# A change to a kernel

A Trainium2 kernel in raw Bass. Each change is traced through the code before it is run; then its result is given, and at the end why.

## The inputs

From the reference program:

~~~python
D_MODEL = 1024
BATCH = 1
SEQ = 1024
DEPTH = 1
N_BRANCH = 4
BW = 256
EPS = 1e-6
RWKV_HEADS = 4
RWKV_HEAD = BW // RWKV_HEADS
RWKV_DECAY_LORA = 64
RWKV_A_LORA = 64
RWKV_SHIFT_WIDTH = 3 * BW + RWKV_DECAY_LORA + RWKV_A_LORA
RWKV_LN_EPS = 64e-5
HGRN_HEADS = 4
HGRN_EXPAND = BW // HGRN_HEADS
HGRN_VHEAD = BW // HGRN_HEADS
HGRN_CHUNK = 64
RET_HEADS = 4
RET_VHEAD = BW // RET_HEADS
RET_QKHEAD = RET_VHEAD // 2
RET_QK = RET_HEADS * RET_QKHEAD
RET_CHUNK = 128
ROPE_BASE = 10000.0
LRU_BLOCKS = 4
LRU_BLOCK = BW // LRU_BLOCKS
CONV_WIDTH = 4
LRU_C = 8.0
IN_SPLITS = (
    BW, BW, BW, RWKV_DECAY_LORA, RWKV_A_LORA, BW,
    BW, BW, BW, BW,
    RET_QK, RET_QK, BW, BW,
    BW, BW,
    N_BRANCH * D_MODEL,
)
IN_WIDTH = sum(IN_SPLITS)
kernel_name = "hybrid_rwkv7_hgrn2_retnet_rglru_trunk"
~~~

The reference program's inputs, by name, type and shape:

~~~text
x: float32 [1, 1024, 1024]
c: float32 [1, 1024]
norm_g: float32 [1, 1024]
w_mod: float32 [1, 1024, 3072]
b_mod: float32 [1, 3072]
w_in: float32 [1, 1024, 7552]
rwkv_mu: float32 [1, 896]
rwkv_w0: float32 [1, 256]
rwkv_w2: float32 [1, 64, 256]
rwkv_a0: float32 [1, 256]
rwkv_a2: float32 [1, 64, 256]
rwkv_kk: float32 [1, 256]
rwkv_ka: float32 [1, 256]
rwkv_rk: float32 [1, 256]
rwkv_ln_g: float32 [1, 256]
rwkv_ln_b: float32 [1, 256]
hgrn_lb: float32 [1, 256]
hgrn_norm_g: float32 [1, 256]
ret_norm_g: float32 [1, 256]
lru_conv_w: float32 [1, 4, 256]
lru_conv_b: float32 [1, 256]
lru_wa: float32 [1, 4, 64, 64]
lru_ba: float32 [1, 256]
lru_wx: float32 [1, 4, 64, 64]
lru_bx: float32 [1, 256]
lru_lam: float32 [1, 256]
w_branch: float32 [1, 4, 256, 1024]
w_out: float32 [1, 1024, 1024]
final_g: float32 [1024]
~~~

## The kernel

This version passes the check below. Parts that the changes do not touch are left out, as marked.

~~~python
from contextlib import ExitStack
import numpy as np
import concourse.bass as bass
from concourse import mybir
F32 = mybir.dt.float32
F32R = mybir.dt.float32r
ACT = mybir.ActivationFunctionType
ALU = mybir.AluOpType
P = 128
T = 1024
D = 1024
BW = 256
KT = D // P
HALF = 512
NT = T // P
C = 64
RET_SCALE = 32 ** -0.5
EPS = 1e-6
RWKV_LN_EPS = 64e-5
LEVELS = (64, 32, 16, 8, 4, 2, 1)
NLOW = 6
AR, AK, AV, AWA, AG = 0, 2, 4, 6, 7
BQ, BF, BI, BG = 9, 11, 13, 15
CQ, CK, CV, CG = 17, 18, 19, 21
DX, DG = 23, 25
MG = 27
PARAMS = (("c", 8), ("norm_g", 8), ("b_mod", 16), ("mu", 7), ("w0", 2), ("a0", 2), ("kk", 2), ("ka", 2),
          ("rk", 2), ("ln_g", 2), ("ln_b", 2), ("lb", 2), ("hgrn_g", 2), ("ret_g", 2), ("conv_w", 8),
          ("conv_b", 2), ("ba", 2), ("bx", 2), ("lam", 2), ("eps", 1), ("ln_eps", 1), ("gamma_c", 1))
TABLES = (("ident", 128), ("blockones", 128), ("perm", 128), ("xi", 128), ("zeta", 128), ("decay", 512),
          ("low", NLOW * 32), ("m_rwkv", 128), ("lev", 4 * 32), ("up1", 32), ("eye", 32), ("half", 2), ("ret_head", 4))
def columns(fields):
    at, n = {}, 0
    for name, k in fields:
        at[name] = (n, n + k)
        n += k
    return at, n
PCOL, NPAR = columns(PARAMS)
TCOL, NTAB = columns(TABLES)
PROJ = {DX: 0, DX + 1: 1, DG: 2, DG + 1: 3, AR: 8, AR + 1: 9, AK: 10, AK + 1: 11, AV: 12, AV + 1: 13, AWA: 16,
        CQ: 20, CK: 21, CG: 6, CG + 1: 7, CV: 6, CV + 1: 7, BI: 10, BI + 1: 11, BQ: 0, BQ + 1: 1, AG: 2, AG + 1: 3,
        BG: 10, BG + 1: 11}
TIME_MAJOR = {CV: (22, 0), CV + 1: (22, 1), BI: (8, 0), BI + 1: (8, 1)}
GATED = (DG, DG + 1, CG, CG + 1, AG, AG + 1, BG, BG + 1)
BULK_D = [DX, DX + 1, DG, DG + 1]
BULK_A = [AR, AR + 1, AK, AK + 1, AV, AV + 1, AWA]
BULK_C = [CQ, CK, CV, CV + 1, CG, CG + 1]
BULK_B = [BF, BF + 1, AG, AG + 1, BI, BI + 1, BQ, BQ + 1, BG, BG + 1]
FIRST = len(BULK_D)
MERGE_BRANCHES = (3, 2, 0, 1)
MERGE_TILES = [(b, m) for b in MERGE_BRANCHES for m in (4, 5, 6, 7, 2, 3, 0, 1)]
BULK = (BULK_D + BULK_A + BULK_C + [MG + 8 * b + m for b, m in MERGE_TILES[:16]] + BULK_B
        + [MG + 8 * b + m for b, m in MERGE_TILES[16:]])
BULK_AT = {ct: n for n, ct in enumerate(BULK)}
Y_SLOT = {3: 2, 2: 6, 0: 2, 1: 10}
MERGED = 16
Y_HI = {3: 0, 2: 2, 0: 0, 1: 2}
Y_LO_COUNT = {3: (2, 2), 2: (4, 4), 0: (6, 6), 1: (8, 10)}
def build(nc, ins, out_d):
    x_d, w_mod_d, w_in_d, w_branch_d, w_out_d = (ins[n] for n in ("x", "w_mod", "w_in", "w_branch", "w_out"))
    with ExitStack() as ctx:
        def sb(name, shape, dt=F32):
            return ctx.enter_context(nc.sbuf_tensor(name, shape, dt))
        def sem(name):
            return ctx.enter_context(nc.semaphore(name))
        counts = {}
        def after(s):
            counts[s.name] = counts.get(s.name, 0) + 1
            return counts[s.name]
        s_params_landed = sem("params_landed")
        s_x_landed = [sem(f"x_landed{i}") for i in range(8)]
        s_mod_acc = sem("mod_acc")
        s_w_mod_landed = [sem(f"w_mod_landed{i}") for i in range(8)]
        s_w4_ready = sem("w4_ready")
        s_hn_a_ready = sem("hn_a_ready")
        s_tables_landed = sem("tables_landed")
        s_lru_w_zero = sem("lru_w_zero")
        s_lru_w_landed = sem("lru_w_landed")
        s_w_lo_ready = sem("w_lo_ready")
        s_w_landed = [sem(f"w_landed{i}") for i in range(2)]
        s_br_done = sem("br_done")
        s_w_branch_landed = [sem(f"w_branch_landed{i}") for i in range(2)]
        s_y_ready = [sem(f"y_ready{i}") for i in range(4)]
        s_y_hi_ready = sem("y_hi_ready")
        s_y_lo_ready = sem("y_lo_ready")
        s_w_branch_ready = sem("w_branch_ready")
        s_gate_acc = sem("gate_acc")
        s_pool_step = sem("pool_step")
# ... lines 89 to 103 left out
        s_xn_turned = sem("xn_turned")
        s_ones_ready = sem("ones_ready")
        s_mod_done = sem("mod_done")
        s_mod_read = sem("mod_read")
# ... lines 108 to 166 left out
        s_cond_ready = sem("cond_ready")
# ... lines 168 to 214 left out
        slots = sb("slots", [P, 24, T])
# ... lines 216 to 223 left out
        bank = [ctx.enter_context(nc.psum_tensor(f"bank{i}", [P, HALF], F32)) for i in range(8)]
        def slot(i):
            return slots[:, i, :]
        def pair(i):
            return slots[:, i:i + 2, :]
        def pc(name, j=0):
            a = PCOL[name][0] + j
            return par[:, a:a + 1]
        def pcs(name):
            a, b = PCOL[name]
            return par[:, a:b]
        def tb(name):
            a, b = TCOL[name]
            return tab[:, a:b]
        def st(a, n):
            return stage[:, a:a + n]
        ident, blockones = tb("ident"), tb("blockones")
        cond, ssq, rs, gs, sh = (small[:, a:a + 8] for a in (0, 8, 16, 24, 32))
# ... lines 242 to 244 left out
        ones = small[:, 70:71]
        e_last = [small[:, 72 + 2 * i:74 + 2 * i] for i in range(2)]
        acc = [slot(i) for i in range(2)]
        w_mod = [slot(2 + i) for i in range(8)]
# ... lines 249 to 268 left out
        def m13(h):
            return m_all[:, h % 2, 0, h // 2, :]
        def m24(h):
            return m_all[:, h % 2, 1, h // 2, :]
        UU = st(3844, 256).rearrange("p (h t) -> p h t", h=4)
        Ud = st(4100, 128).rearrange("p (h t) -> p h t", h=4)
        Td = st(4228, 128).rearrange("p (h t) -> p h t", h=4)
        G = st(4356, 128)
# ... lines 277 to 292 left out
        OUT_W = (12, 13, 14, 15, 8, 9, 0, 1)
        def over(name, at, dt=F32):
            return nc.alloc_sbuf_tensor_at(name, [P, T], dt, offset=at)[:, :]
        row = 4 * T
        def first_w(name, s0):
            return nc.alloc_sbuf_tensor_at(name, [P, 4, 4 * P], F32R, offset=slots_at + row * s0)[:, :, :]
# ... lines 299 to 302 left out
        out_w_lo = [over(f"out_w_lo{k}", slots_at + row * s, F32R) for k, s in enumerate(OUT_W)]
        out_w_hi = [over(f"out_w_hi{k}", (stage_at if k < 4 else slots_at) + row * k, F32R) for k in range(KT)]
        gate_w = [slot(4 + i) for i in range(4)]
        ones2 = st(4 * T, P)
# ... lines 307 to 312 left out
        merged_hi = [hn_hi[:, i, :] for i in range(2)]
        merged_lo = [hn_lo[:, i, :] for i in range(2)]
        xr = [over(f"xr{i}", hn_hi_at + row * (2 + i)) for i in range(4)]
        final_g = over("final_gain", hn_hi_at + row * 6)
        fin_tmp = over("fin_tmp", hn_hi_at + row * 7)
        fin_squares = over("fin_squares", hn_lo_at + row * 2)
        block = ctx.enter_context(nc.Block())
        @block.sync
        def _(sp):
            sp.dma_start(par[:, :], ins["params"]).then_inc(s_params_landed, 16)
            for i in range(NT // 2):
                sp.dma_start(slot(MERGED + i), x_d[0, i * P:(i + 1) * P, :]).then_inc(s_x_landed[i], 16)
            for half in range(2):
                for k in range(KT):
                    if half:
                        sp.wait_ge(s_mod_acc, k + 1 if k < KT - 1 else 9)
                    src = w_mod_d[0, k * P:(k + 1) * P, 0:2 * D].rearrange("p (g c) -> p g c", g=2)
                    sp.dma_start(w_mod[k].rearrange("p (g c) -> p g c", g=2),
                                 src[:, :, half * HALF:(half + 1) * HALF]).then_inc(s_w_mod_landed[k], 16)
                if half:
                    for i in range(NT // 2, NT):
                        sp.dma_start(slot(MERGED + i), x_d[0, i * P:(i + 1) * P, :]).then_inc(s_x_landed[i], 16)
                src = w_in_d[0, half * 512:(half + 1) * 512, DX * P:(DX + 4) * P]
                sp.dma_start(w4_raw[half], src.rearrange("(k p) c -> p k c", p=P)).then_inc(s_w_landed[half], 16)
            merge = 0
            for bi, ct in enumerate(BULK):
                if bi < FIRST:
                    continue
                if bi == FIRST:
                    for src, dst in ((ins["tables"][:, P:], tab[:, P:]), (ins["wa2"], wa2[:, :]),
                                     (ins["reset64"], reset)):
                        sp.dma_start(dst, src).then_inc(s_tables_landed, 16)
                    sp.wait_ge(s_lru_w_zero, 1)
                    for g, name in enumerate(("lru_wa", "lru_wx")):
                        for q in range(4):
                            j, r = q // 2, slice(64 * (q % 2), 64 * (q % 2) + 64)
                            sp.dma_start(lru_w[r, 2 * g + j, r], ins[name][0, q, :, :]).then_inc(
                                s_lru_w_landed, 16)
                for p in range(2):
                    if bi > FIRST:
                        sp.wait_ge(s_w_lo_ready, 2 * (bi - FIRST) + p - 1)
                    else:
                        sp.wait_ge(s_w4_ready, 4 * p + 1)
                    src = w_in_d[0, p * 512:(p + 1) * 512, ct * P:(ct + 1) * P]
                    sp.dma_start(w_raw[p][:, :, :], src.rearrange("(k p) c -> p k c", p=P)).then_inc(
                        s_w_landed[p], 16)
                if ct >= MG:
                    b, m = MERGE_TILES[merge]
                    if merge >= 2:
                        sp.wait_ge(s_br_done, 2 * (merge - 1))
                    src = w_branch_d[0, b, :, m * P:(m + 1) * P]
                    sp.dma_start(w_branch[merge % 2][:, :, :], src.rearrange("(k p) c -> p k c", p=P)).then_inc(
                        s_w_branch_landed[merge % 2], 16)
                    merge += 1
        @block.gpsimd
        def _(pool):
            nc.gpsimd.memset(lru_w[:, :, :], 0.0).then_inc(s_lru_w_zero, 1)
            def split_out_w(k):
                pool.wait_ge(s_x_landed[k], 32)
                if k < 4:
                    pool.wait_ge(s_y_ready[1], 4)
                else:
                    pool.wait_ge(s_gate_acc, 8)
                nc.gpsimd.tensor_copy(out_w_hi[k], out_w_raw[k]).then_inc(s_pool_step, 1)
                pool.wait_ge(s_pool_step, after(s_pool_step))
                nc.gpsimd.tensor_tensor(out_w_lo[k], out_w_raw[k], out_w_hi[k].bitcast(F32), ALU.subtract).then_inc(s_out_w_ready, 1)
            def split_y(b, j, cols, y_hi_count):
                pool.wait_ge(s_y_hi_ready, y_hi_count)
                lo = y_lo[Y_SLOT[b]][:, j, cols]
                nc.gpsimd.tensor_tensor(lo, slot(Y_SLOT[b] + j)[:, cols], y_hi[:, Y_HI[b] + j, cols].bitcast(F32),
                                        ALU.subtract).then_inc(s_y_lo_ready, 1)
            merge = 0
            for p in range(2):
                pool.wait_ge(s_w_landed[p], 16)
                if p:
                    pool.wait_ge(s_mod_acc, 15)
                for q in range(FIRST):
                    cols = slice(q * P, (q + 1) * P)
                    nc.gpsimd.tensor_copy(w4_hi[p][:, :, cols], w4_raw[p][:, :, cols]).then_inc(s_pool_step, 1)
                    pool.wait_ge(s_pool_step, after(s_pool_step))
                    nc.gpsimd.tensor_tensor(w4_lo[p][:, :, cols], w4_raw[p][:, :, cols],
                                            w4_hi[p][:, :, cols].bitcast(F32), ALU.subtract).then_inc(s_w4_ready, 1)
            for u in range(9, 16, 2):
                o = (slice(None), u % 8, slice((u // 8) * HALF, (u // 8 + 1) * HALF))
                pool.wait_ge(s_hn_hi_ready, u + 1)
                pool.wait_ge(s_hn_f32_ready, u - 3)
                nc.gpsimd.tensor_tensor(hn_lo[o], hn_f32[u % 4], hn_hi[o].bitcast(F32), ALU.subtract).then_inc(s_hn_odd_ready, 1)
            for bi in range(FIRST, len(BULK)):
                for p in range(2):
                    pool.wait_ge(s_w_landed[p], 16 * (bi - FIRST + 2))
                    if bi > FIRST:
                        if p == 0:
                            pool.wait_ge(s_w_first_used, bi - FIRST)
                        else:
                            pool.wait_ge(s_proj_done, 2 * bi)
                    nc.gpsimd.tensor_copy(w_hi[p][:, :, :], w_raw[p][:, :, :]).then_inc(s_w_hi_ready, 1)
                    pool.wait_ge(s_w_hi_ready, after(s_w_hi_ready))
                    nc.gpsimd.tensor_tensor(w_lo[p][:, :, :], w_raw[p][:, :, :],
                                            w_hi[p][:, :, :].bitcast(F32), ALU.subtract).then_inc(s_w_lo_ready, 1)
                if BULK[bi] >= MG:
                    b, m = MERGE_TILES[merge]
                    h, z = merge % 2, merge // 2
                    pool.wait_ge(s_w_branch_landed[h], 16 * (z + 1))
                    nc.gpsimd.tensor_copy(w_branch_hi[h][:, :, :], w_branch[h][:, :, :]).then_inc(s_pool_step, 1)
                    pool.wait_ge(s_pool_step, after(s_pool_step))
                    nc.gpsimd.tensor_tensor(w_branch_lo[h][:, :, :], w_branch[h][:, :, :],
                                            w_branch_hi[h][:, :, :].bitcast(F32), ALU.subtract)\
# ... lines 420 to 423 left out
                    elif merge == 24:
                        for q in range(4):
                            split_y(b, q % 2, slice(q // 2 * HALF, (q // 2 + 1) * HALF), 7 + q)
                    merge += 1
                if bi > len(BULK) - KT:
                    split_out_w(bi - (len(BULK) - KT) - 1)
                if BULK_AT[MG + 8 * 3 + 6] <= bi < BULK_AT[MG + 8 * 3 + 6] + 2:
                    j = bi - BULK_AT[MG + 8 * 3 + 6]
                    pool.wait_ge(s_ret_norm_ready, 4 * j + 4)
                    nc.gpsimd.tensor_tensor(slot(18 + j), slot(18 + j), slot(16 + j), ALU.mult).then_inc(s_pool_step, 1)
                    pool.wait_ge(s_pool_step, after(s_pool_step))
                    nc.gpsimd.tensor_scalar(slot(18 + j), slot(18 + j), pc("ret_g", j), None, ALU.mult)\
                        .then_inc(s_pool_step, 1)
                    pool.wait_ge(s_pool_step, after(s_pool_step))
                    pool.wait_ge(s_evac, 2 * (BULK_AT[CG] + j + 1))
                    nc.gpsimd.tensor_tensor(slot(6 + j), slot(18 + j), slot(6 + j), ALU.mult).then_inc(s_y_ready[2], 1)
                    pool.wait_ge(s_y_ready[2], j + 1)
                    nc.gpsimd.tensor_copy(y_hi[:, Y_HI[2] + j, :], slot(6 + j)).then_inc(s_y_hi_ready, 1)
                    split_y(2, j, slice(0, T), 3 + j)
            split_out_w(KT - 1)
        @block.tensor
        def _(pe):
            mm = pe.matmul
            state = {"bi": FIRST, "merge": 0, "piece": 0, "turned": 0, "after_merge": False}
            def project(count):
                for _ in range(count):
# ... lines 450 to 452 left out
                    if state["after_merge"]:
                        pe.wait_ge(s_merged, 2 * state["merge"])
                        pe.wait_ge(s_evac, 2 * bi)
                        state["after_merge"] = False
                    elif bi >= 2:
                        pe.wait_ge(s_evac, 2 * bi - 2)
# ... lines 459 to 461 left out
            def turn_tile(ct):
                bi = BULK_AT[ct]
                for n in range(2):
                    pe.wait_ge(s_evac, 2 * bi + n + 1)
                    for i4 in range(4):
                        last = pe.transpose(bank[(0 if bi % 2 == 0 else 2) + n][:, i4 * P:(i4 + 1) * P],
                                            slot(PROJ[ct])[:, n * HALF + i4 * P:n * HALF + (i4 + 1) * P], ident)
                    last.then_inc(s_tm_turned, 1)
                state["turned"] += 1
            def stream(bi, ct, banks, parts=(0, 1, 2, 3), ks=(0, 1, 2, 3)):
                for p in range(2):
                    for n in range(2):
                        if 2 * p + n not in parts:
                            continue
                        if n == 0 and 0 in ks:
                            pe.wait_ge(s_w_lo_ready, 2 * (bi - FIRST) + p + 1)
                        o = bank[banks[n]][:, :]
                        for k4 in ks:
                            k = 4 * p + k4
                            for q, (h, w) in enumerate(((hn_hi, w_hi), (hn_lo, w_hi), (hn_hi, w_lo))):
                                last = mm(o, w[p][:, k4, :], h[:, k, n * HALF:(n + 1) * HALF],
                                          start=(p == 0 and k4 == 0 and q == 0), stop=(p == 1 and k4 == 3 and q == 2))
                        if 3 not in ks:
                            continue
                        if p == 1:
                            last.then_inc(s_proj_done, 1)
                        elif n == 1:
                            last.then_inc(s_w_first_used, 1)
                if 3 in parts and 3 in ks:
                    state["bi"] += 1
            def project_part(part):
                bi = state["bi"]
                if part == 0:
                    pe.wait_ge(s_evac, 2 * bi - 2)
                    if BULK[bi - 2] in TIME_MAJOR:
                        pe.wait_ge(s_tm_ready, 2 * state["turned"])
                stream(bi, BULK[bi], (0, 1) if bi % 2 == 0 else (2, 3), (part,))
            def fill(count):
                for _ in range(count):
                    merge_piece(state["piece"] % 10)
                    state["piece"] += 1
            def merge_piece(piece):
# ... lines 504 to 514 left out
                if mi:
                    pe.wait_ge(s_merged, 2 * mi - 1 + n)
                hi, lo = y_hi[:, Y_HI[b]:Y_HI[b] + 2, n * HALF:(n + 1) * HALF], y_lo[y][:, :, n * HALF:(n + 1) * HALF]
                w_h, w_l = w_branch_hi[mi % 2], w_branch_lo[mi % 2]
                for k in range(2):
                    for q, (w, h) in enumerate(((w_h, hi), (w_h, lo), (w_l, hi))):
                        last = mm(bank[2 + n][:, :], w[:, k, :], h[:, k, :], start=(k == 0 and q == 0),
                                  stop=(k == 1 and q == 2))
                last.then_inc(s_br_done, 1)
                if n == 1:
                    state["merge"] += 1
                    state["after_merge"] = True
            def turn_x(u):
                n, k = u // 8, u % 8
                if 4 <= u < 8:
                    pe.wait_ge(s_hn_a_ready, u - 3)
                elif u >= 8:
                    pe.wait_ge(s_hn_f32_ready, u - 7)
                    pe.wait_ge(s_hn_hi_ready, u - 3)
                if u == 8:
                    pe.wait_ge(s_xn_ready, 8)
                for i4 in range(4):
                    last = pe.transpose(bank[4 + u % 4][:, i4 * P:(i4 + 1) * P],
                                        slot(MERGED + 4 * n + i4)[:, k * P:(k + 1) * P], ident)
                last.then_inc(s_xn_turned, 1)
            def modulation(half, o):
                for m in range(8):
                    if m % 4 == 0:
                        pe.wait_ge(s_mod_acc, 9 * half + 8 + m // 4)
                    last = mm(o[:, m:m + 1], acc[half][:, m * P:(m + 1) * P], ones, start=True, stop=True)
                last.then_inc(s_mod_done, 1)
            def hn_tile(u):
                if u < 8:
                    pe.wait_ge(s_hn_even_ready, u + 1)
                elif u % 2 == 0:
                    pe.wait_ge(s_hn_even_ready, 8 + (u - 8) // 2 + 1)
                else:
                    pe.wait_ge(s_hn_odd_ready, (u - 9) // 2 + 1)
            def first_products(n, k, q):
                p, k4 = k // 4, k % 4
                cols = slice(q * P, (q + 1) * P)
                for z, (h, w) in enumerate(((hn_hi, w4_hi), (hn_lo, w4_hi), (hn_hi, w4_lo))):
                    last = mm(bank[q][:, :], w[p][:, k4, cols], h[:, k, n * HALF:(n + 1) * HALF],
                              start=(k == 0 and z == 0), stop=(k == KT - 1 and z == 2))
                if k == KT - 1:
                    last.then_inc(s_proj_done, 1)
            def warm(count):
                for _ in range(count):
                    mm(bank[0][:, 0:P], ident, ident, start=True, stop=True)
            pe.wait_ge(s_ident_landed, 16)
            pe.wait_ge(s_x_rms, 1)
            warm(20)
            pe.wait_ge(s_xn_ready, 4)
            for u in range(4):
                turn_x(u)
            pe.wait_ge(s_ones_ready, 1)
            modulation(0, bank[3])
            warm(10)
            for k in range(2):
                hn_tile(k)
                for q in range(2):
                    if k == 0:
                        pe.wait_ge(s_w4_ready, q + 1)
                    first_products(0, k, q)
            pe.wait_ge(s_w4_ready, 3)
            for k in range(2):
                first_products(0, k, 2)
            for k in range(2, 4):
                hn_tile(k)
                for q in range(3):
                    first_products(0, k, q)
            for u in range(4, 7):
                turn_x(u)
            pe.wait_ge(s_mod_read, 2)
            pe.wait_ge(s_w4_ready, 4)
            for k in range(4):
                first_products(0, k, 3)
            pe.wait_ge(s_hn_a_ready, 4)
            modulation(1, bank[7])
            pe.wait_ge(s_mod_read, 5)
            turn_x(7)
            for k in range(4, 8):
                hn_tile(k)
                for q in range(2):
                    if k == 4:
                        pe.wait_ge(s_w4_ready, 4 + q + 1)
                    first_products(0, k, q)
            pe.wait_ge(s_w4_ready, 7)
            for k in range(4, 8):
                first_products(0, k, 2)
            for u in range(8, 12):
                turn_x(u)
            pe.wait_ge(s_w4_ready, 8)
            for k in range(4, 8):
# ... lines 609 to 623 left out
            for j in range(2):
                pe.wait_ge(s_conv_ready, j + 1)
                for g in range(2):
                    for n in range(2):
# ... lines 628 to 630 left out
                        if j:
                            pe.wait_ge(s_gates_ready, 2 * g + n + 1)
                        mm(bank[q][:, :], lru_w[:, 2 * g + j, :], slot(4 + j)[:, n * HALF:(n + 1) * HALF],
                           start=True, stop=True).then_inc(s_gates_done, 1)
            project(8)
            project_part(0)
            pe.wait_ge(s_a_tanh, 1)
            for j in range(2):
                for g in range(2):
                    for n in range(2):
# ... lines 641 to 645 left out
                        mm(bank[4 + 2 * g + n][:, :], wa2[r, j * P:(j + 1) * P],
                           slot(16)[r, n * HALF:(n + 1) * HALF], start=True, stop=True).then_inc(s_gates_done, 1)
                project_part(1 + j)
            project_part(3)
            def head_sums(src, turn):
                for j in range(2):
                    pe.wait_ge(s_squares, 2 * turn + j + 1)
                    for n in range(2):
                        mm(bank[4 + 2 * j + n][:, :], blockones,
                           slot(src + j)[:, n * HALF:(n + 1) * HALF], start=True, stop=True).then_inc(s_head_sums, 1)
            pe.wait_ge(s_gates_ready, 16)
            for q in range(2):
                pe.wait_ge(s_evac, 2 * (BULK_AT[CQ + q] + 1))
                for n in range(2):
                    mm(bank[4 + 2 * q + n][:, :], tb("perm"), slot(20 + q)[:, n * HALF:(n + 1) * HALF],
                       start=True, stop=True).then_inc(s_rot_done, 1)
            project(1)
# ... lines 663 to 677 left out
            def ret_scores(i):
                pe.wait_ge(s_ret_q_ready, i + 1)
                if i >= 2:
                    pe.wait_ge(s_ret_p_ready, i - 1)
                mm(bank[5 + i % 2][:, :], slot(21)[:, i * P:(i + 1) * P], ret_q[i % 2], start=True, stop=True).then_inc(s_ret_s_done, 1)
# ... lines 683 to 706 left out
            def turn(o, src):
                return pe.transpose(o, src, ident)
# ... lines 709 to 741 left out
            def each(f):
                for h in range(4):
                    for c in range(2):
                        last = f(h, slice(64 * c, 64 * c + 64), c)
                return last
            def blocks32(f):
                for h in range(4):
                    for q in range(4):
                        last = f(h, slice(32 * q, 32 * q + 32), slice(32 * (q % 2), 32 * (q % 2) + 32),
                                 slice(32 * h, 32 * h + 32), (32 * q, 32 * q))
                return last
# ... lines 753 to 925 left out
            for n in range(2):
                mm(bank[4 + n][:, :], ones2, slot(3)[:, n * HALF:(n + 1) * HALF], start=True, stop=True).then_inc(s_gate_done, 1)
            fill(10)
            def out_products(tt, n, ks):
                for k in ks:
                    for q, (m, w) in enumerate(((merged_hi, out_w_hi), (merged_lo, out_w_hi), (merged_hi, out_w_lo))):
                        last = mm(bank[(2 * tt + n) % 8][:, :], m[tt % 2][:, k * P:(k + 1) * P],
                                  w[k][:, n * HALF:(n + 1) * HALF], start=(k == 2 and q == 0),
                                  stop=(k == 1 and q == 2))
                return last
            pe.wait_ge(s_out_w_ready, KT)
            pe.wait_ge(s_gate_read, 2)
            pe.wait_ge(s_merged, 62)
            pe.wait_ge(s_merged_lo_ready, 1)
            for n in range(2):
                out_products(0, n, range(2, KT))
            pe.wait_ge(s_merged_lo_ready, 2)
            for n in range(2):
# ... lines 944 to 952 left out
        def _(act):
            act.dma_start(ident, ins["tables"][:, 0:P]).then_inc(s_ident_landed, 16)
            def halves(n):
                return slice(n * HALF, (n + 1) * HALF)
            act.wait_ge(s_params_landed, 16)
            nc.scalar.activation(cond, pcs("c"), ACT.Silu).then_inc(s_cond_ready, 1)
            act.wait_ge(s_cond_ready, after(s_cond_ready))
            def squares_of_x(n):
                for i in range(4 * n, 4 * n + 4):
                    act.wait_ge(s_x_landed[i], 16)
                    nc.scalar.activation(scratch, slot(MERGED + i), ACT.Square, accum_out=ssq[:, i:i + 1])\
                        .then_inc(s_squares_step, 1)
                    act.wait_ge(s_squares_step, after(s_squares_step))
                half = slice(4 * n, 4 * n + 4)
                nc.scalar.activation(rs[:, half], ssq[:, half], ACT.Sqrt, scale=1.0 / D, bias=pc("eps"))\
                    .then_inc(s_x_rms, 1)
                act.wait_ge(s_x_rms, after(s_x_rms))
            def normalise_x(n):
                act.wait_ge(s_rs_ready, n + 1)
                for i in range(4 * n, 4 * n + 4):
                    nc.scalar.activation(slot(MERGED + i), slot(MERGED + i), ACT.Copy, scale=rs[:, i:i + 1])\
                        .then_inc(s_xn_ready, 1)
                    act.wait_ge(s_xn_ready, after(s_xn_ready))
            squares_of_x(0)
            normalise_x(0)
            def scaled(o, u):
                act.wait_ge(s_xn_turned, u + 1)
                return nc.scalar.activation(o, bank[4 + u % 4][:, :], ACT.Identity, scale=gs[:, u % 8:u % 8 + 1],
                                            bias=sh[:, u % 8:u % 8 + 1])
            def first_evac(q):
                n, ct = q // FIRST, BULK[q % FIRST]
                act.wait_ge(s_proj_done, q + 1)
                nc.scalar.activation(slot(PROJ[ct])[:, halves(n)], bank[q % FIRST][:, :],
                                     ACT.Silu if ct in GATED else ACT.Copy).then_inc(s_evac, 1)
                act.wait_ge(s_evac, after(s_evac))
            act.wait_ge(s_mod_read, 3)
            for u in range(4):
                scaled(hn_f32[u], u).then_inc(s_hn_a_ready, 1)
                act.wait_ge(s_hn_a_ready, after(s_hn_a_ready))
                nc.scalar.activation(hn_hi[:, u, halves(0)], hn_f32[u], ACT.Copy).then_inc(s_hn_hi_ready, 1)
                act.wait_ge(s_hn_hi_ready, after(s_hn_hi_ready))
            squares_of_x(1)
            act.wait_ge(s_mod_read, 6)
            for u in range(4, 8):
                scaled(hn_hi[:, u, halves(0)], u).then_inc(s_hn_hi_ready, 1)
                act.wait_ge(s_hn_hi_ready, after(s_hn_hi_ready))
            normalise_x(1)
            act.wait_ge(s_mod_done, 2)
            first_evac(0)
            first_evac(1)
            for u in range(8, 16):
                scaled(hn_hi[:, u % 8, halves(1)], u).then_inc(s_hn_hi_ready, 1)
                act.wait_ge(s_hn_hi_ready, after(s_hn_hi_ready))
                if u in (9, 11):
                    first_evac(2 + (u - 9) // 2)
            act.wait_ge(s_params_ready, 1)
            nc.scalar.activation(sc2, sc1, ACT.Exp, scale=-1.0).then_inc(s_params_exp, 1)
            act.wait_ge(s_params_exp, after(s_params_exp))
            act.wait_ge(s_params_ready, 2)
            nc.scalar.activation(lball, sc4, ACT.Exp).then_inc(s_params_exp, 1)
            act.wait_ge(s_params_exp, after(s_params_exp))
            state = {"bi": FIRST, "merge": 0}
# ... lines 1015 to 1030 left out
            def evac_turned(ct, turned):
                bi = BULK_AT[ct]
                s0, j = TIME_MAJOR[ct]
                dst = pair(s0).rearrange("p a t -> p (a t)").rearrange("p (i c) -> p i c", i=NT)
                for n in range(2):
                    act.wait_ge(s_tm_turned, 2 * turned + n + 1)
                    nc.scalar.activation(dst[:, 4 * n:4 * n + 4, j * P:(j + 1) * P],
                                         bank[(0 if bi % 2 == 0 else 2) + n][:, :].rearrange("p (i c) -> p i c", c=P),
                                         ACT.Copy).then_inc(s_tm_ready, 1)
                    act.wait_ge(s_tm_ready, after(s_tm_ready))
            def merge_gate():
                bi, mi = state["bi"], state["merge"]
                for n in range(2):
                    act.wait_ge(s_proj_done, 2 * bi + n + 1)
                    if mi:
                        act.wait_ge(s_merged, 2 * (mi - 1) + n + 1)
                    nc.scalar.activation(sig[n], bank[n][:, :], ACT.Sigmoid).then_inc(s_evac, 1)
                    act.wait_ge(s_evac, after(s_evac))
                state["bi"] += 1
                state["merge"] += 1
# ... lines 1051 to 1074 left out
            evac(1)
            def cast_y(b, j, cols):
                nc.scalar.activation(y_hi[:, Y_HI[b] + j, cols], slot(Y_SLOT[b] + j)[:, cols], ACT.Copy)\
                    .then_inc(s_y_hi_ready, 1)
# ... lines 1079 to 1121 left out
            def squares(src, tmp):
                for j in range(2):
                    nc.scalar.activation(slot(tmp + j), slot(src + j), ACT.Square).then_inc(s_squares, 1)
                    act.wait_ge(s_squares, after(s_squares))
            def roots(tmp, turn, scale, eps):
                for j in range(2):
                    act.wait_ge(s_head_sums, 4 * turn + 2 * j + 2)
                    for n in range(2):
                        nc.scalar.activation(slot(tmp + j)[:, halves(n)], bank[4 + 2 * j + n][:, :],
                                             ACT.Sqrt, scale=scale, bias=pc(eps)).then_inc(s_roots, 1)
                        act.wait_ge(s_roots, after(s_roots))
# ... lines 1133 to 1150 left out
            for i in range(NT):
# ... lines 1152 to 1161 left out
                for b in range(2):
                    nc.scalar.activation(UU[:, :, 32 * b:32 * b + 32], Ud, ACT.Copy,
                                         scale=tb("half")[:, b:b + 1]).then_inc(s_a_uu_ready, 1)
                    act.wait_ge(s_a_uu_ready, after(s_a_uu_ready))
                act.wait_ge(s_a_p_done, i + 1)
# ... lines 1167 to 1265 left out
            for q in range(4):
                act.wait_ge(s_y_ready[1], q + 1)
                cast_y(1, q % 2, halves(q // 2))
            for k in range(KT):
                if k >= 4:
                    act.wait_ge(s_gate_acc, k - 3)
                    merge_gate()
                act.dma_start(gate_w[k % 4], w_mod_d[0, k * P:(k + 1) * P, 2 * D:3 * D]).then_inc(
                    s_w_mod_landed[k % 4], 16)
                act.dma_start(out_w_raw[k], w_out_d[0, k * P:(k + 1) * P, :]).then_inc(s_x_landed[k], 16)
            act.dma_start(slot(2), ins["b_gate"].partition_broadcast(P)).then_inc(s_b_gate_landed, 16)
            for _ in range(4):
                merge_gate()
            act.dma_start(xr[0], x_d[0, 0:P, :]).then_inc(s_xr_landed[0], 16)
            act.dma_start(final_g, ins["final_g"].partition_broadcast(P)).then_inc(s_final_g_landed, 16)
            def split_merged(tt, ks=slice(0, KT)):
                if tt >= 2:
                    act.wait_ge(s_out_done, 2 * (tt - 1))
                nc.scalar.activation(merged_hi[tt % 2].rearrange("p (k t) -> p k t", t=P)[:, ks, :],
                                     slots[:, MERGED + ks.start:MERGED + ks.stop, tt * P:(tt + 1) * P], ACT.Copy)\
                    .then_inc(s_merged_hi_ready, 1)
                act.wait_ge(s_merged_hi_ready, after(s_merged_hi_ready))
            act.wait_ge(s_proj_done, 2 * len(BULK))
            split_merged(0, slice(2, KT))
            act.wait_ge(s_merged, 63)
            split_merged(0, slice(0, 2))
            split_merged(1)
            for i in range(1, 4):
                act.dma_start(xr[i], x_d[0, i * P:(i + 1) * P, :]).then_inc(s_xr_landed[i], 16)
            for tt in range(NT):
                if tt + 2 < NT:
# ... lines 1297 to 1306 left out
                if tt + 4 < NT:
                    act.wait_ge(s_stored[tt % 4], 16)
                    act.dma_start(xr[tt % 4], x_d[0, (tt + 4) * P:(tt + 5) * P, :]).then_inc(
                        s_xr_landed[tt % 4], 16)
            for i in range(4):
                act.wait_ge(s_stored[i], 32)
        @block.vector
        def _(dve):
            def halves(n):
                return slice(n * HALF, (n + 1) * HALF)
            MUL, ADD, SUB, MAX = ALU.mult, ALU.add, ALU.subtract, ALU.max
            nc.vector.memset(ones, 1.0).then_inc(s_ones_ready, 1)
            dve.wait_ge(s_ones_ready, after(s_ones_ready))
            dve.wait_ge(s_params_landed, 16)
            lam = pcs("lam")
            nc.vector.tensor_scalar(sc3, lam, -1.0, None, MUL).then_inc(s_vector_step, 1)
            dve.wait_ge(s_vector_step, after(s_vector_step))
            nc.vector.tensor_tensor(sc1, lam, sc3, MAX).then_inc(s_params_ready, 1)
            dve.wait_ge(s_params_ready, after(s_params_ready))
            lb = pcs("lb")
            nc.vector.tensor_tensor(sc4, lb, lb, SUB).then_inc(s_params_ready, 1)
            dve.wait_ge(s_params_ready, after(s_params_ready))
            dve.wait_ge(s_cond_ready, 1)
            def accumulate(half, k):
                dve.wait_ge(s_w_mod_landed[k], 16 * (half + 1))
                if k == 0:
                    nc.vector.tensor_scalar(acc[half], w_mod[0], cond[:, 0:1], None, MUL).then_inc(s_mod_acc, 1)
                    dve.wait_ge(s_mod_acc, after(s_mod_acc))
                    return
                for cols in ((slice(0, HALF), slice(HALF, T)) if k == KT - 1 else (slice(0, T),)):
                    nc.vector.scalar_tensor_tensor(out=acc[half][:, cols], in0=w_mod[k][:, cols],
                                                   scalar=cond[:, k:k + 1], in1=acc[half][:, cols], op0=MUL,
                                                   op1=ADD).then_inc(s_mod_acc, 1)
                    dve.wait_ge(s_mod_acc, after(s_mod_acc))
            def gains(half, o):
                b_mod, ks = pcs("b_mod"), slice(4 * half, 4 * half + 4)
                dve.wait_ge(s_mod_done, half + 1)
                nc.vector.tensor_tensor(sh[:, ks], o[:, 0:4], b_mod[:, ks], ADD).then_inc(s_mod_read, 1)
                dve.wait_ge(s_mod_read, after(s_mod_read))
                nc.vector.scalar_tensor_tensor(out=gs[:, ks], in0=o[:, 4:8], scalar=1.0,
                                               in1=b_mod[:, 8 + 4 * half:12 + 4 * half], op0=ADD, op1=ADD)\
                    .then_inc(s_mod_read, 1)
                dve.wait_ge(s_mod_read, after(s_mod_read))
                nc.vector.tensor_tensor(gs[:, ks], gs[:, ks], pcs("norm_g")[:, ks], MUL).then_inc(s_mod_read, 1)
                dve.wait_ge(s_mod_read, after(s_mod_read))
            def scaled(u):
                dve.wait_ge(s_hn_hi_ready, u + 1)
                if u >= 12 and u % 2:
                    dve.wait_ge(s_hn_odd_ready, (u - 13) // 2 + 1)
                nc.vector.tensor_scalar(hn_f32[u % 4], bank[4 + u % 4][:, :], gs[:, u % 8:u % 8 + 1],
                                        sh[:, u % 8:u % 8 + 1], MUL, ADD).then_inc(s_hn_f32_ready, 1)
                dve.wait_ge(s_hn_f32_ready, after(s_hn_f32_ready))
            def remainder(u):
                if u < 4:
                    dve.wait_ge(s_hn_hi_ready, u + 1)
                o = (slice(None), u % 8, halves(u // 8))
                nc.vector.tensor_tensor(hn_lo[o], hn_f32[u % 4], hn_hi[o].bitcast(F32), SUB)\
                    .then_inc(s_hn_even_ready, 1)
                dve.wait_ge(s_hn_even_ready, after(s_hn_even_ready))
            def root_inverse(half):
                ks = slice(4 * half, 4 * half + 4)
                dve.wait_ge(s_x_rms, half + 1)
                nc.vector.reciprocal(rs[:, ks], rs[:, ks]).then_inc(s_rs_ready, 1)
                dve.wait_ge(s_rs_ready, after(s_rs_ready))
            for k in range(KT):
                accumulate(0, k)
                if k == 2:
                    root_inverse(0)
            gains(0, bank[3])
            for k in range(KT):
                accumulate(1, k)
                if k < 4:
                    remainder(k)
            gains(1, bank[7])
            for u in range(4, 8):
                scaled(u)
                remainder(u)
                if u == 4:
                    root_inverse(1)
            for u in range(8, 17):
                if u < 16:
                    scaled(u)
                if u % 2 == 1:
                    remainder(u - 1)
            dve.wait_ge(s_params_exp, 1)
            nc.vector.tensor_scalar(sc1, sc2, 2.0, None, ADD).then_inc(s_vector_step, 1)
            dve.wait_ge(s_vector_step, after(s_vector_step))
            nc.vector.reciprocal(sc1, sc1).then_inc(s_vector_step, 1)
            dve.wait_ge(s_vector_step, after(s_vector_step))
            nc.vector.tensor_tensor(sc1, sc1, sc2, MUL).then_inc(s_vector_step, 1)
            dve.wait_ge(s_vector_step, after(s_vector_step))
            nc.vector.tensor_tensor(sc2, sc1, sc1, MUL).then_inc(s_vector_step, 1)
            dve.wait_ge(s_vector_step, after(s_vector_step))
            dve.wait_ge(s_params_exp, 2)
# ... lines 1401 to 1502 left out
            def by_chunk(ap):
                return ap.rearrange("p (i t) -> p i t", t=P)
            def over_chunks(name):
                return tb(name).unsqueeze(1).to_broadcast([P, NT, P])
# ... lines 1507 to 1515 left out
            def ret_mask_q(i):
                q_all = slot(20)[:, i * P:(i + 1) * P].unsqueeze(1).to_broadcast([P, 4, P])
                if i >= 2:
                    dve.wait_ge(s_ret_s_done, i - 1)
                nc.vector.tensor_tensor(ret_q[i % 2], q_all, heads.to_broadcast([P, 4, P]), MUL)\
                    .then_inc(s_ret_q_ready, 1)
                dve.wait_ge(s_ret_q_ready, after(s_ret_q_ready))
# ... lines 1523 to 1556 left out
            def normed(o, tmp, turn, gain, g, final):
                for j in range(2):
                    dve.wait_ge(s_roots, 4 * turn + 2 * j + 2)
                    nc.vector.reciprocal(slot(tmp + j), slot(tmp + j)).then_inc(s_vector_step, 1)
                    dve.wait_ge(s_vector_step, after(s_vector_step))
                    nc.vector.tensor_tensor(slot(o + j), slot(o + j), slot(tmp + j), MUL).then_inc(s_vector_step, 1)
                    dve.wait_ge(s_vector_step, after(s_vector_step))
                    nc.vector.scalar_tensor_tensor(out=slot(g + j), in0=slot(o + j), scalar=pc(gain, j),
                                                   in1=slot(g + j), op0=MUL, op1=MUL).then_inc(final, 1)
                    dve.wait_ge(final, after(final))
# ... lines 1567 to 1588 left out
            def merge():
                merge_half(0)
                merge_half(1)
# ... lines 1592 to 1595 left out
                def four(s):
                    return pair(s)[:, :, tsl].rearrange("p j (c t) -> p j c t", t=C)
                def jc(ap):
                    return ap.rearrange("p (j c) t -> p j c t", c=2)
# ... lines 1600 to 1624 left out
                def heads_of(ap, par):
                    return ap.rearrange("p (j o) t -> p j o t", o=2)[:, :, par, :]
                def small_table(ap, n):
                    return ap.unsqueeze(1).to_broadcast([P, n, 32])
# ... lines 1629 to 1824 left out
            for k in range(KT):
                if k >= 4:
                    merge()
                dve.wait_ge(s_w_mod_landed[k % 4], 32 + 16 * (k // 4 + 1))
                if k == 0:
                    nc.vector.tensor_scalar(slot(3), gate_w[0], cond[:, 0:1], None, MUL).then_inc(s_gate_acc, 1)
                    dve.wait_ge(s_gate_acc, after(s_gate_acc))
                else:
# ... lines 1833 to 1839 left out
            for n in range(2):
# ... lines 1841 to 1843 left out
                dve.wait_ge(s_gate_read, after(s_gate_read))
            def split_merged(tt, ks=slice(0, KT)):
                dve.wait_ge(s_merged_hi_ready, after(s_merged_lo_ready))
                tt_hi = merged_hi[tt % 2].rearrange("p (k t) -> p k t", t=P)[:, ks, :]
                nc.vector.tensor_tensor(merged_lo[tt % 2].rearrange("p (k t) -> p k t", t=P)[:, ks, :],
                                        slots[:, MERGED + ks.start:MERGED + ks.stop, tt * P:(tt + 1) * P],
                                        tt_hi.bitcast(F32), SUB).then_inc(s_merged_lo_ready, 1)
                dve.wait_ge(s_merged_lo_ready, counts[s_merged_lo_ready.name])
# ... lines 1852 to 1876 left out
TAB_DMAS = 48
# ... lines 1878 to 1898 left out
    ks, qs = p[:, None] % 32, np.arange(32)[None]
# ... lines 1900 to 1916 left out
def kernel(**inputs):
# ... lines 1918 to 1920 left out
    consts = shape_tables()
    def cols(v):
        return v.reshape(-1, P).T
    fields = {
# ... lines 1925 to 1941 left out
    ins = {n[3:]: nc.dram_tensor(n, v.shape, F32, kind="ExternalInput").ap() for n, v in arrays.items()}
    out = nc.dram_tensor("out", (1, T, D), F32, kind="ExternalOutput").ap()
# ... lines 1944 to 1947 left out
~~~

## The check

Each version is built for the chip and then run in the instruction-level simulator with its race detector on. The run must end, and the outputs must be finite and agree with the reference within bounds. A version can fail by a data race, a semaphore race, a deadlock, NaN or inf, wrong values, a read of memory that it has not written, or a refusal by the build. The simulator fills memory that was never written with NaN and refuses most reads of bytes that still belong to an earlier tile.

## Change 1, to the kernel above

~~~diff
--- before.py
+++ after.py
@@ -47,6 +47,7 @@
 BULK_C = [CQ, CK, CV, CV + 1, CG, CG + 1]
 BULK_B = [BF, BF + 1, AG, AG + 1, BI, BI + 1, BQ, BQ + 1, BG, BG + 1]
 FIRST = len(BULK_D)
+MOD_DVE = (6, 5)
 MERGE_BRANCHES = (3, 2, 0, 1)
 MERGE_TILES = [(b, m) for b in MERGE_BRANCHES for m in (4, 5, 6, 7, 2, 3, 0, 1)]
 BULK = (BULK_D + BULK_A + BULK_C + [MG + 8 * b + m for b, m in MERGE_TILES[:16]] + BULK_B
@@ -70,6 +71,7 @@
         s_params_landed = sem("params_landed")
         s_x_landed = [sem(f"x_landed{i}") for i in range(8)]
         s_mod_acc = sem("mod_acc")
+        s_mod_pieces = sem("mod_pieces")
         s_w_mod_landed = [sem(f"w_mod_landed{i}") for i in range(8)]
         s_w4_ready = sem("w4_ready")
         s_hn_a_ready = sem("hn_a_ready")
@@ -325,15 +327,17 @@
             for half in range(2):
                 for k in range(KT):
                     if half:
-                        sp.wait_ge(s_mod_acc, k + 1 if k < KT - 1 else 9)
+                        if k < MOD_DVE[0]:
+                            sp.wait_ge(s_mod_acc, k + 1)
+                        else:
+                            sp.wait_ge(s_mod_pieces, 1)
                     src = w_mod_d[0, k * P:(k + 1) * P, 0:2 * D].rearrange("p (g c) -> p g c", g=2)
                     sp.dma_start(w_mod[k].rearrange("p (g c) -> p g c", g=2),
                                  src[:, :, half * HALF:(half + 1) * HALF]).then_inc(s_w_mod_landed[k], 16)
-                if half:
-                    for i in range(NT // 2, NT):
-                        sp.dma_start(slot(MERGED + i), x_d[0, i * P:(i + 1) * P, :]).then_inc(s_x_landed[i], 16)
                 src = w_in_d[0, half * 512:(half + 1) * 512, DX * P:(DX + 4) * P]
                 sp.dma_start(w4_raw[half], src.rearrange("(k p) c -> p k c", p=P)).then_inc(s_w_landed[half], 16)
+            for i in range(NT // 2, NT):
+                sp.dma_start(slot(MERGED + i), x_d[0, i * P:(i + 1) * P, :]).then_inc(s_x_landed[i], 16)
             merge = 0
             for bi, ct in enumerate(BULK):
                 if bi < FIRST:
@@ -385,7 +389,8 @@
             for p in range(2):
                 pool.wait_ge(s_w_landed[p], 16)
                 if p:
-                    pool.wait_ge(s_mod_acc, 15)
+                    pool.wait_ge(s_mod_acc, MOD_DVE[0] + 1 + min(MOD_DVE[1], 6))
+                    pool.wait_ge(s_mod_pieces, 2)
                 for q in range(FIRST):
                     cols = slice(q * P, (q + 1) * P)
                     nc.gpsimd.tensor_copy(w4_hi[p][:, :, cols], w4_raw[p][:, :, cols]).then_inc(s_pool_step, 1)
@@ -537,11 +542,20 @@
                     last = pe.transpose(bank[4 + u % 4][:, i4 * P:(i4 + 1) * P],
                                         slot(MERGED + 4 * n + i4)[:, k * P:(k + 1) * P], ident)
                 last.then_inc(s_xn_turned, 1)
+            def modulation_pieces(half, o):
+                ks = range(MOD_DVE[half], KT)
+                for k in ks:
+                    pe.wait_ge(s_w_mod_landed[k], 16 * (half + 1))
+                    for m in range(8):
+                        last = mm(o[:, m:m + 1], w_mod[k][:, m * P:(m + 1) * P], cond[:, k:k + 1],
+                                  start=(k == ks[0] and m == 0), stop=False, skip_group_check=True)
+                last.then_inc(s_mod_pieces, 1)
             def modulation(half, o):
                 for m in range(8):
                     if m % 4 == 0:
-                        pe.wait_ge(s_mod_acc, 9 * half + 8 + m // 4)
-                    last = mm(o[:, m:m + 1], acc[half][:, m * P:(m + 1) * P], ones, start=True, stop=True)
+                        pe.wait_ge(s_mod_acc, (MOD_DVE[0] + 1) * half + MOD_DVE[half] + m // 4)
+                    last = mm(o[:, m:m + 1], acc[half][:, m * P:(m + 1) * P], ones, start=False, stop=True,
+                              skip_group_check=True)
                 last.then_inc(s_mod_done, 1)
             def hn_tile(u):
                 if u < 8:
@@ -563,13 +577,15 @@
                     mm(bank[0][:, 0:P], ident, ident, start=True, stop=True)
             pe.wait_ge(s_ident_landed, 16)
             pe.wait_ge(s_x_rms, 1)
-            warm(20)
+            warm(16)
+            pe.wait_ge(s_cond_ready, 1)
+            modulation_pieces(0, bank[3])
+            pe.wait_ge(s_ones_ready, 1)
+            modulation(0, bank[3])
             pe.wait_ge(s_xn_ready, 4)
             for u in range(4):
                 turn_x(u)
-            pe.wait_ge(s_ones_ready, 1)
-            modulation(0, bank[3])
-            warm(10)
+            warm(8)
             for k in range(2):
                 hn_tile(k)
                 for q in range(2):
@@ -590,6 +606,7 @@
             for k in range(4):
                 first_products(0, k, 3)
             pe.wait_ge(s_hn_a_ready, 4)
+            modulation_pieces(1, bank[7])
             modulation(1, bank[7])
             pe.wait_ge(s_mod_read, 5)
             turn_x(7)
@@ -991,11 +1008,11 @@
                 act.wait_ge(s_hn_a_ready, after(s_hn_a_ready))
                 nc.scalar.activation(hn_hi[:, u, halves(0)], hn_f32[u], ACT.Copy).then_inc(s_hn_hi_ready, 1)
                 act.wait_ge(s_hn_hi_ready, after(s_hn_hi_ready))
-            squares_of_x(1)
             act.wait_ge(s_mod_read, 6)
             for u in range(4, 8):
                 scaled(hn_hi[:, u, halves(0)], u).then_inc(s_hn_hi_ready, 1)
                 act.wait_ge(s_hn_hi_ready, after(s_hn_hi_ready))
+            squares_of_x(1)
             normalise_x(1)
             act.wait_ge(s_mod_done, 2)
             first_evac(0)
@@ -1333,7 +1350,7 @@
                     nc.vector.tensor_scalar(acc[half], w_mod[0], cond[:, 0:1], None, MUL).then_inc(s_mod_acc, 1)
                     dve.wait_ge(s_mod_acc, after(s_mod_acc))
                     return
-                for cols in ((slice(0, HALF), slice(HALF, T)) if k == KT - 1 else (slice(0, T),)):
+                for cols in ((slice(0, HALF), slice(HALF, T)) if k == MOD_DVE[half] - 1 else (slice(0, T),)):
                     nc.vector.scalar_tensor_tensor(out=acc[half][:, cols], in0=w_mod[k][:, cols],
                                                    scalar=cond[:, k:k + 1], in1=acc[half][:, cols], op0=MUL,
                                                    op1=ADD).then_inc(s_mod_acc, 1)
@@ -1368,12 +1385,12 @@
                 dve.wait_ge(s_x_rms, half + 1)
                 nc.vector.reciprocal(rs[:, ks], rs[:, ks]).then_inc(s_rs_ready, 1)
                 dve.wait_ge(s_rs_ready, after(s_rs_ready))
-            for k in range(KT):
+            for k in range(MOD_DVE[0]):
                 accumulate(0, k)
                 if k == 2:
                     root_inverse(0)
             gains(0, bank[3])
-            for k in range(KT):
+            for k in range(MOD_DVE[1]):
                 accumulate(1, k)
                 if k < 4:
                     remainder(k)
@@ -1381,8 +1398,7 @@
             for u in range(4, 8):
                 scaled(u)
                 remainder(u)
-                if u == 4:
-                    root_inverse(1)
+            root_inverse(1)
             for u in range(8, 17):
                 if u < 16:
                     scaled(u)
~~~

### Trace

1. The hunks in order.
 - `MOD_DVE = (6, 5)`: new constant, the number of k blocks that Vector accumulates per half.
 - `s_mod_pieces`: new semaphore.
 - SP, half 1: the reload of `w_mod[k]` waits `s_mod_acc >= k+1` for k<6, else `s_mod_pieces >= 1`. The x loads for tiles 4..7 (slots 20..23) move after both `w4_raw` loads.
 - Pool, p=1: waits `s_mod_acc >= 6+1+5 = 12` and `s_mod_pieces >= 2`, where it waited 15.
 - PE: `modulation_pieces` reads `w_mod[k]` and `cond` and writes columns 0..7 of `bank[3]` or `bank[7]`. `modulation` changes counts and flags, and the start order and warm counts change.
 - ACT: `squares_of_x(1)` moves after the `scaled` loop for u=4..7.
 - DVE: the split k becomes `MOD_DVE[half] - 1`, the loops shorten, and `root_inverse(1)` moves after the u=4..7 loop.

2. Counts of `s_mod_acc`. Half 0: k=0 gives 1, k=1..4 give 2,3,4,5, and k=5 is the split block: columns 0:512 give 6, columns 512:1024 give 7. Half 1: k=0..3 give 8,9,10,11, and k=4 gives 12 and 13. PE in `modulation(0)` waits 0+6+0=6 and then 7. In `modulation(1)` it waits 7+5=12 and then 13. Columns m=0..3 of `acc` need the first piece, m=4..7 the second. The PE counts fit.

3. SP in half 1, against those counts. k=0 waits 1, when block 0 is read. k=3 waits 4, when block 3 is read. k=4 waits 5, when block 4 is read. k=5 is below `MOD_DVE[0]`, so it executes `sp.wait_ge(s_mod_acc, k + 1)`, that is 6. Does 6 mean that `w_mod[5]` is no longer read? By step 2, 6 is only the first column piece. The second, `nc.vector.scalar_tensor_tensor(out=acc[half][:, cols], in0=w_mod[k][:, cols], ...)` with cols = 512:1024, is issued after DVE's own wait for 6 and finishes with 7.

4. The bytes. `w_mod[5]` is `slot(7)`. The DMA destination is `w_mod[k].rearrange("p (g c) -> p g c", g=2)`, which is all 1024 columns, g=1 being 512:1024. The Vector read of 512:1024 and this DMA write overlap in 128 partitions by 2048 bytes.

5. Can another wait order them? Before the k=5 DMA, SP has waited `s_mod_acc` 1..5 and now 6. No `s_mod_pieces` wait comes before k=6, and `s_mod_pieces` 1 comes from PE after blocks 6 and 7, without regard to Vector's block 5. The DMA starts on SP as soon as 6 arrives; Vector starts its second piece on the same value. They are two successors of one event, with no edge between them. The old code waited 9 for its split block k=7, the count after both pieces. The split moved to k=5 and the special case did not follow. The read and the write are unordered.

6. Half 1 of the same pattern, in Pool. Pool waits 12, which covers k=0..3 and the first columns of k=4; `w_mod[4]` columns 512:1024 (slot 6) are read up to 13. `s_mod_pieces >= 2` comes from PE after blocks 5..7, with PE not waiting for 13. The old 15 = 9+6 covered blocks 0..5 in full. Whether `w4_hi[1]` or `w4_lo[1]` lies on slot 6 is in left-out lines 299 to 302, so this second race stays a possibility only.

7. PSUM flags in `modulation_pieces(0, bank[3])`. k=6, m=0 has start=True and clears the written bits of the whole bank in the quadrants touched. m=1..7 at k=6 find clear bits and overwrite; k=7 and `modulation` with start=False add. The Trainium skill's PSUM page states exactly this: a first flag clears the bank's bits, and later unflagged writes overwrite where the bit is clear. Eight sums on disjoint columns are sound. No other matmul goes to bank 3 in between: the warm ones use bank 0 and `turn_x` uses banks 4..7.

8. Bank 7 in half 1. `turn_x(3)` filled it, and ACT's `scaled(…, 3)` read it before `s_hn_a_ready` 4, which PE awaits before `modulation_pieces(1, bank[7])`. `turn_x(7)` waits `s_mod_read` 5, after `gains(1)` has read `o[:, 4:8]` and `o[:, 0:4]`. Closed by `pe.wait_ge(s_mod_read, 5)`. For bank 3, `first_products(0, k, 3)` comes after `pe.wait_ge(s_mod_read, 2)`, after both reads.

9. New operands. `w_mod[k][:, m*P:(m+1)*P]` is a [128,128] fp32 stationary operand and `cond[:, k:k+1]` a [128,1] moving one, the shape of the existing `ones` product. Writer of `w_mod[k]`: the SP DMA, with `s_w_mod_landed[k]` 16 or 32 awaited. Writer of `cond`: ACT's Silu, with `pe.wait_ge(s_cond_ready, 1)` before the first read. Both are awaited.

10. SP for k=6 and 7 waits `s_mod_pieces` 1, raised by the last matmul of half 0. Matmuls complete in program order, so all the reads of `w_mod[6]` and `w_mod[7]` are done. Vector no longer reads those blocks.

11. Does anything lock? PE's pieces for half 0 need only the first loads, `s_x_rms` 1 and `cond`. `modulation(0)` needs accumulation to 7, which needs landed blocks 0..5 plus `root_inverse(0)` at k=2, fed by `s_x_rms` 1; that comes from ACT and the x loads 0..3. Half 1's pieces need `s_hn_a_ready` 4, from ACT after `s_mod_read` 3. Nothing waits backwards.

12. The moved norm work. ACT's u=4..7 `scaled` need `s_xn_turned` 8, where `turn_x(7)` needs `s_mod_read` 5, raised before Vector's u loop. Then ACT raises `s_x_rms` 2, Vector runs `root_inverse(1)`, and ACT's `normalise_x(1)` waits `s_rs_ready` 2. PE reaches `turn_x(8)` later and waits `s_xn_ready` 8. No cycle. Vector's `scaled(7)` waits `s_hn_hi_ready` 8, which ACT raises before `squares_of_x(1)`, so that order also closes.

13. Weighing. PSUM accumulation, PE counts and the moved waits hold. The fault in steps 3 to 5 is present on every schedule as a missing edge: SP's DMA write of `slot(7)` on `s_mod_acc` 6 against Vector's read of its upper 512 columns, which ends only at 7. It occurs near the start of the kernel, before step 6's possible race. Even if the values survive because the DMA's first byte comes late, the race detector should report it. The forecast is a data race on `w_mod[5]`.

Verdict before the run: it fails with a data race (chance of passing: 4 in 100).

### Result

The version failed with a data race.

~~~text
RaceCondition: Single-core race (core 0)
READ(slots) without proper synchronization with prior op WRITE(slots) that updates w_mod_landed5 to 32, but this READ only waited on w_mod_landed5 >= 16. The prior op is SDMA packets on HWDGE queue of SP (qSPDynamicHW) engines 0,1,2,3,4,5,6,7,8,9,10,11,12,13,14,15 (#19 on engine 0).
Prior Instruction I-111 :  SP DMACopy wait:S[mod_acc]>=6 out=[dt.float32@slots_set+7168:[[24576, 128], [512, 2], [1, 512]]] in=[dt.float32@in_w_mod_set+1966592:[[3072, 128], [1024, 2], [1, 512]]] queue=qSPDynamicHW mode=Copy oob_is_err=True cce_op=AluOpType.bypass single_packet=False ant_dge_precooked=True  update:S[w_mod_landed5]+=16
Current Instruction I-10332 : DVE TensorScalarPtr wait:S[mod_acc]>=6 out=[dt.float32@slots_set+512:[[24576, 128], [1, 512]]] in=[dt.float32@slots_set+7680:[[24576, 128], [1, 512]], dt.float32@small_set+5:[[80, 128], [1, 1]], dt.float32@slots_set+512:[[24576, 128], [1, 512]]] op0=AluOpType.mult reverse0=False op1=AluOpType.add reverse1=False apply_transpose=False is_tensor_scalar_addr=False is_scalar_tensor_tensor=True is_tensor_tensor_scan=False negate_second_output=False  update:S[mod_acc]++1
~~~

## Trying a fix

Steps 3 to 5 found this: I-111 writes `w_mod[5]` at `mod_acc` 6, unordered with I-10332, which reads offset 7680. SP must await 7, the split block's second increment. Step 6's Pool wait of 12 stops equally short of `w_mod[4]`'s last read, so it becomes 13.

~~~diff
--- before.py
+++ after.py
@@ -329,5 +329,5 @@
                     if half:
                         if k < MOD_DVE[0]:
-                            sp.wait_ge(s_mod_acc, k + 1)
+                            sp.wait_ge(s_mod_acc, k + 1 if k < MOD_DVE[0] - 1 else k + 2)
                         else:
                             sp.wait_ge(s_mod_pieces, 1)
@@ -390,5 +390,5 @@
                 pool.wait_ge(s_w_landed[p], 16)
                 if p:
-                    pool.wait_ge(s_mod_acc, MOD_DVE[0] + 1 + min(MOD_DVE[1], 6))
+                    pool.wait_ge(s_mod_acc, MOD_DVE[0] + 1 + MOD_DVE[1] + 1)
                     pool.wait_ge(s_mod_pieces, 2)
                 for q in range(FIRST):
~~~

Count 7 arrives after both Vector reads of `w_mod[5]`, and 13 after both of `w_mod[4]`. Vector reaches 7 on first loads alone, and 13 without Pool's second weight half, so neither wait closes a cycle. `MOD_DVE` and the Tensor share stay. What remains is a hidden second fault, chiefly in the moved `squares_of_x(1)`, whose `scratch` lies in left-out lines; the printed waits around it hold. Chance of passing: 87 in 100.

The patched version passed the check.

The run confirms both waits together: the race on block 5 is gone, with no deadlock and no fault behind it, though the patched version was not run on a chip. SP's 7 cures the fault; the reload gives up its overlap with the second piece. Pool's 13 was not tested alone, and whether it is needed rests on the left-out layout of `w4_hi` and `w4_lo`. No other printed place needs mending.

## Why change 1 failed

The rule comes from the code: where one block is accumulated in two counted pieces, its buffer is free as a whole only at the count of the second. Before the change the split block was k=7, and SP's special wait of 9, the count after both its pieces, protected the reload.

A chip could be harmed too (not run). The Trainium skill's DMA page puts HWDGE first byte near 0.6 µs, and its VectorE page gives 691 ns for an fp32 `tensor_tensor` of 512 elements. If the `scalar_tensor_tensor` here takes about as long, the tail of the read may meet half 1 weights.

The trace in hindsight. The forecast of the trace was right and for the right cause; steps 3 to 5 decided it.

Step 6 rested on left-out lines. The patched version also waits for the last read of block 4 in half 1, so it lacks that gap. Whether the gap was a real overlap stays open, since the layout of `w4_hi` and `w4_lo` is not printed, the first run stopped at block 5, and the second tested both waits together. The PSUM flags of step 7 and the waits of steps 11 and 12 hold in the patched version, which passed in the simulator.

To carry over. When a change moves which iteration is split into two counted pieces, recount every wait that frees that iteration's buffer: a reload of the whole buffer needs the count of the last piece, or a wait on something ordered after it.
